# Rotary half of the attention scores: zero-padded queries replaced by packed half-array matmuls, with the attention loops of four engines paired

A Trainium2 kernel in raw Bass, reviewed for correctness before it was run.

## The reference

~~~python
import math
import jax, jax.numpy as jnp
from jax import lax
import numpy as np
D_MODEL = 2048
BATCH = 1
SEQ = 512
DEPTH = 1
N_MEM = 256
MEM_HEADS = 4
MEM_HEAD_DIM = 128
MEM_WIDTH = MEM_HEADS * MEM_HEAD_DIM
MLA_HEADS = 8
QK_NOPE = 128
QK_ROPE = 64
V_HEAD = 128
Q_LORA = 512
KV_LORA = 512
ROPE_THETA = 10000.0
MAX_POS_OFFSET = 4096
Q_BLOCK = 128
MLA_WIDTH = MLA_HEADS * V_HEAD
LRU_WIDTH = 1024
LRU_BLOCKS = 8
LRU_BLOCK_DIM = LRU_WIDTH // LRU_BLOCKS
CONV_WIDTH = 4
CONV_PAD_LEFT = 2
LRU_C = 8.0
MIX_WIDTH = MLA_WIDTH + LRU_WIDTH
SPLIT_CQ = Q_LORA
SPLIT_CKV = SPLIT_CQ + KV_LORA
SPLIT_KPE = SPLIT_CKV + QK_ROPE
SPLIT_LRUX = SPLIT_KPE + LRU_WIDTH
IN_WIDTH = SPLIT_LRUX + LRU_WIDTH
PEER_HEADS = 8
N_KEYS = 128
N_EXPERTS = N_KEYS * N_KEYS
PEER_QUERY = 256
PEER_HALF = PEER_QUERY // 2
PEER_TOPK = 16
TOKEN_BLOCK = 128
DN_ALPHA = (2.0 * DEPTH) ** 0.25
DN_BETA = (8.0 * DEPTH) ** -0.25
LN_EPS = 1e-5
RMS_EPS = 1e-6
kernel_name = "hybrid_mla_rglru_peer_encoder"
def layer_norm(x, g, b):
    xf = x.astype(jnp.float32)
    mu = jnp.mean(xf, axis=-1, keepdims=True)
    var = jnp.mean(jnp.square(xf - mu), axis=-1, keepdims=True)
    return ((xf - mu) * lax.rsqrt(var + LN_EPS)).astype(x.dtype) * g + b
def rms_norm(x, g):
    xf = x.astype(jnp.float32)
    return (xf * lax.rsqrt(jnp.mean(xf * xf, axis=-1, keepdims=True) + RMS_EPS)).astype(x.dtype) * g
def rope_tables(positions, dtype):
    inv_freq = ROPE_THETA ** (-jnp.arange(0, QK_ROPE, 2, dtype=jnp.float32) / QK_ROPE)
    ang = positions.astype(jnp.float32)[..., None] * inv_freq
    return jnp.cos(ang).astype(dtype), jnp.sin(ang).astype(dtype)
def apply_rope(t, cos, sin):
    t1, t2 = jnp.split(t, 2, axis=-1)
    return jnp.concatenate([t1 * cos - t2 * sin, t2 * cos + t1 * sin], axis=-1)
def mla_attention(c_q, c_kv, k_pe, cos, sin, q_norm_g, w_uq, kv_norm_g, w_ukv):
    B, S, _ = c_q.shape
    q = (rms_norm(c_q, q_norm_g) @ w_uq).reshape(B, S, MLA_HEADS, QK_NOPE + QK_ROPE)
    q_nope = q[..., :QK_NOPE]
    q_pe = apply_rope(q[..., QK_NOPE:], cos[:, :, None, :], sin[:, :, None, :])
    kv = (rms_norm(c_kv, kv_norm_g) @ w_ukv).reshape(B, S, MLA_HEADS, QK_NOPE + V_HEAD)
    k_nope = kv[..., :QK_NOPE]
    v = kv[..., QK_NOPE:]
    k_rot = apply_rope(k_pe, cos, sin)
    scale = (QK_NOPE + QK_ROPE) ** -0.5
    nb = S // Q_BLOCK
    def to_blocks(t):
        return t.reshape(B, nb, Q_BLOCK, *t.shape[2:]).swapaxes(0, 1)
    def attend(blk):
        qn, qp = blk
        s = (jnp.einsum('bqhd,bkhd->bhqk', qn, k_nope)
             + jnp.einsum('bqhr,bkr->bhqk', qp, k_rot))
        p = jax.nn.softmax(s.astype(jnp.float32) * scale, axis=-1).astype(v.dtype)
        return jnp.einsum('bhqk,bkhd->bqhd', p, v)
    o = lax.map(attend, (to_blocks(q_nope), to_blocks(q_pe)))
    return o.swapaxes(0, 1).reshape(B, S, MLA_WIDTH)
def centred_depthwise_conv(x, w, b):
    S = x.shape[1]
    xp = jnp.pad(x, ((0, 0), (CONV_PAD_LEFT, CONV_WIDTH - 1 - CONV_PAD_LEFT), (0, 0)))
    out = b + xp[:, 0:S] * w[0]
    for k in range(1, CONV_WIDTH):
        out = out + xp[:, k:k + S] * w[k]
    return out
def rg_lru(xc, wa, ba, wx, bx, lam, reverse):
    B, S, _ = xc.shape
    xb = xc.reshape(B, S, LRU_BLOCKS, LRU_BLOCK_DIM)
    r = jax.nn.sigmoid(jnp.einsum('bsni,nij->bsnj', xb, wa).reshape(B, S, LRU_WIDTH) + ba)
    i = jax.nn.sigmoid(jnp.einsum('bsni,nij->bsnj', xb, wx).reshape(B, S, LRU_WIDTH) + bx)
    log_a = -LRU_C * r.astype(jnp.float32) * jax.nn.softplus(-lam.astype(jnp.float32))
    a = jnp.exp(log_a)
    b_in = jnp.sqrt(-jnp.expm1(2.0 * log_a)) * (i * xc).astype(jnp.float32)
    def combine(e1, e2):
        a1, b1 = e1
        a2, b2 = e2
        return a1 * a2, a2 * b1 + b2
    _, h = lax.associative_scan(combine, (a, b_in), axis=1, reverse=reverse)
    return h.astype(xc.dtype)
def memory_cross_attention(x, mem, wq, wk, wv, wo):
    B, S, _ = x.shape
    M = mem.shape[1]
    q = (x @ wq).reshape(B, S, MEM_HEADS, MEM_HEAD_DIM)
    k = (mem @ wk).reshape(B, M, MEM_HEADS, MEM_HEAD_DIM)
    v = (mem @ wv).reshape(B, M, MEM_HEADS, MEM_HEAD_DIM)
    s = jnp.einsum('bshd,bmhd->bhsm', q, k).astype(jnp.float32) * (MEM_HEAD_DIM ** -0.5)
    p = jax.nn.softmax(s, axis=-1).astype(v.dtype)
    o = jnp.einsum('bhsm,bmhd->bshd', p, v).reshape(B, S, MEM_WIDTH)
    return o @ wo
def peer_ffn(x, w_pq, sub_keys1, sub_keys2, peer_u, peer_v):
    B, S, D = x.shape
    T = B * S
    xt = x.reshape(T, D)
    q = (xt @ w_pq).reshape(T, PEER_HEADS, PEER_QUERY)
    s1 = jnp.einsum('thd,nd->thn', q[..., :PEER_HALF], sub_keys1).astype(jnp.float32)
    s2 = jnp.einsum('thd,nd->thn', q[..., PEER_HALF:], sub_keys2).astype(jnp.float32)
    v1, i1 = lax.top_k(s1, PEER_TOPK)
    v2, i2 = lax.top_k(s2, PEER_TOPK)
    cand_s = (v1[..., :, None] + v2[..., None, :]).reshape(T, PEER_HEADS, PEER_TOPK * PEER_TOPK)
    cand_i = (i1[..., :, None] * N_KEYS + i2[..., None, :]).reshape(T, PEER_HEADS, PEER_TOPK * PEER_TOPK)
    top_s, pos = lax.top_k(cand_s, PEER_TOPK)
    idx = jnp.take_along_axis(cand_i, pos, axis=-1)
    gate = jax.nn.softmax(top_s, axis=-1).astype(x.dtype)
    nb = T // TOKEN_BLOCK
    def experts(blk):
        xb, ib, gb = blk
        u_sel = jnp.take(peer_u, ib, axis=0)
        act = jax.nn.gelu(jnp.einsum('thkd,td->thk', u_sel, xb), approximate=False) * gb
        v_sel = jnp.take(peer_v, ib, axis=0)
        return jnp.einsum('thk,thkd->td', act, v_sel)
    out = lax.map(experts, (xt.reshape(nb, TOKEN_BLOCK, D),
                            idx.reshape(nb, TOKEN_BLOCK, PEER_HEADS, PEER_TOPK),
                            gate.reshape(nb, TOKEN_BLOCK, PEER_HEADS, PEER_TOPK)))
    return out.reshape(B, S, D)
def setup_inputs(seed: int = 0) -> dict:
    key = jax.random.key(seed)
    ks = iter(jax.random.split(key, 48))
    def nrm(shape, scale):
        return jax.random.normal(next(ks), shape, jnp.float32) * scale
    def gain(shape):
        return 1.0 + nrm(shape, 0.02)
    L = DEPTH
    x = nrm((BATCH, SEQ, D_MODEL), 1.0)
    mem = nrm((BATCH, N_MEM, D_MODEL), 1.0)
    offsets = jax.random.randint(next(ks), (BATCH, 1), 0, MAX_POS_OFFSET, dtype=jnp.int32)
    positions = offsets + jnp.arange(SEQ, dtype=jnp.int32)[None, :]
    in_ln_g = gain((D_MODEL,))
    in_ln_b = nrm((D_MODEL,), 0.02)
    w_in = nrm((L, D_MODEL, IN_WIDTH), D_MODEL ** -0.5)
    q_norm_g = gain((L, Q_LORA))
    w_uq = nrm((L, Q_LORA, MLA_HEADS * (QK_NOPE + QK_ROPE)), Q_LORA ** -0.5)
    kv_norm_g = gain((L, KV_LORA))
    w_ukv = nrm((L, KV_LORA, MLA_HEADS * (QK_NOPE + V_HEAD)), KV_LORA ** -0.5)
    conv_w = nrm((L, CONV_WIDTH, LRU_WIDTH), CONV_WIDTH ** -0.5)
    conv_b = nrm((L, LRU_WIDTH), 0.02)
    lru_wa = nrm((L, 2, LRU_BLOCKS, LRU_BLOCK_DIM, LRU_BLOCK_DIM), LRU_BLOCK_DIM ** -0.5)
    lru_ba = nrm((L, 2, LRU_WIDTH), 0.02)
    lru_wx = nrm((L, 2, LRU_BLOCKS, LRU_BLOCK_DIM, LRU_BLOCK_DIM), LRU_BLOCK_DIM ** -0.5)
    lru_bx = nrm((L, 2, LRU_WIDTH), 0.02)
    a0 = jax.random.uniform(next(ks), (L, 2, LRU_WIDTH), jnp.float32, 0.9, 0.999)
    s0 = a0 ** (1.0 / LRU_C)
    lru_lambda = jnp.log(s0) - jnp.log1p(-s0)
    attn_out_g = gain((L, MLA_WIDTH))
    lru_out_g = gain((L, LRU_WIDTH))
    w_out = nrm((L, MIX_WIDTH, D_MODEL), DN_BETA * MIX_WIDTH ** -0.5)
    ln1_g = gain((L, D_MODEL))
    ln1_b = nrm((L, D_MODEL), 0.02)
    w_mq = nrm((L, D_MODEL, MEM_WIDTH), D_MODEL ** -0.5)
    w_mk = nrm((L, D_MODEL, MEM_WIDTH), D_MODEL ** -0.5)
    w_mv = nrm((L, D_MODEL, MEM_WIDTH), D_MODEL ** -0.5)
    w_mo = nrm((L, MEM_WIDTH, D_MODEL), DN_BETA * MEM_WIDTH ** -0.5)
    ln2_g = gain((L, D_MODEL))
    ln2_b = nrm((L, D_MODEL), 0.02)
    w_pq = nrm((L, D_MODEL, PEER_HEADS * PEER_QUERY), D_MODEL ** -0.5)
    sub_keys1 = nrm((L, N_KEYS, PEER_HALF), PEER_HALF ** -0.5)
    sub_keys2 = nrm((L, N_KEYS, PEER_HALF), PEER_HALF ** -0.5)
    peer_u = nrm((L, N_EXPERTS, D_MODEL), D_MODEL ** -0.5)
    peer_v = nrm((L, N_EXPERTS, D_MODEL), DN_BETA)
    ln3_g = gain((L, D_MODEL))
    ln3_b = nrm((L, D_MODEL), 0.02)
    return {
        "x": x, "mem": mem, "positions": positions,
        "in_ln_g": in_ln_g, "in_ln_b": in_ln_b,
        "w_in": w_in, "q_norm_g": q_norm_g, "w_uq": w_uq, "kv_norm_g": kv_norm_g, "w_ukv": w_ukv,
        "conv_w": conv_w, "conv_b": conv_b,
        "lru_wa": lru_wa, "lru_ba": lru_ba, "lru_wx": lru_wx, "lru_bx": lru_bx, "lru_lambda": lru_lambda,
        "attn_out_g": attn_out_g, "lru_out_g": lru_out_g, "w_out": w_out,
        "ln1_g": ln1_g, "ln1_b": ln1_b,
        "w_mq": w_mq, "w_mk": w_mk, "w_mv": w_mv, "w_mo": w_mo,
        "ln2_g": ln2_g, "ln2_b": ln2_b,
        "w_pq": w_pq, "sub_keys1": sub_keys1, "sub_keys2": sub_keys2,
        "peer_u": peer_u, "peer_v": peer_v,
        "ln3_g": ln3_g, "ln3_b": ln3_b,
    }
def reference(x, mem, positions, in_ln_g, in_ln_b, w_in, q_norm_g, w_uq, kv_norm_g, w_ukv,
              conv_w, conv_b, lru_wa, lru_ba, lru_wx, lru_bx, lru_lambda,
              attn_out_g, lru_out_g, w_out, ln1_g, ln1_b,
              w_mq, w_mk, w_mv, w_mo, ln2_g, ln2_b,
              w_pq, sub_keys1, sub_keys2, peer_u, peer_v, ln3_g, ln3_b):
    cos, sin = rope_tables(positions, x.dtype)
    x = layer_norm(x, in_ln_g, in_ln_b)
    for l in range(DEPTH):
        h = x @ w_in[l]
        c_q = h[..., :SPLIT_CQ]
        c_kv = h[..., SPLIT_CQ:SPLIT_CKV]
        k_pe = h[..., SPLIT_CKV:SPLIT_KPE]
        lru_x = h[..., SPLIT_KPE:SPLIT_LRUX]
        lru_gate = h[..., SPLIT_LRUX:]
        y_attn = mla_attention(c_q, c_kv, k_pe, cos, sin, q_norm_g[l], w_uq[l], kv_norm_g[l], w_ukv[l])
        xc = centred_depthwise_conv(lru_x, conv_w[l], conv_b[l])
        h_fwd = rg_lru(xc, lru_wa[l, 0], lru_ba[l, 0], lru_wx[l, 0], lru_bx[l, 0], lru_lambda[l, 0], False)
        h_bwd = rg_lru(xc, lru_wa[l, 1], lru_ba[l, 1], lru_wx[l, 1], lru_bx[l, 1], lru_lambda[l, 1], True)
        y_lru = (h_fwd + h_bwd) * jax.nn.gelu(lru_gate)
        y_mix = jnp.concatenate([rms_norm(y_attn, attn_out_g[l]), rms_norm(y_lru, lru_out_g[l])], axis=-1)
        x = layer_norm(DN_ALPHA * x + y_mix @ w_out[l], ln1_g[l], ln1_b[l])
        y_mem = memory_cross_attention(x, mem, w_mq[l], w_mk[l], w_mv[l], w_mo[l])
        x = layer_norm(DN_ALPHA * x + y_mem, ln2_g[l], ln2_b[l])
        y_ffn = peer_ffn(x, w_pq[l], sub_keys1[l], sub_keys2[l], peer_u[l], peer_v[l])
        x = layer_norm(DN_ALPHA * x + y_ffn, ln3_g[l], ln3_b[l])
    return x
_drawn_inputs = setup_inputs
def setup_inputs(seed=0):
    import zlib
    import numpy as np
    out = dict(_drawn_inputs(seed))
    spreads = {}
    factors = {'q_norm_g': 2.681,
     'lru_ba': 5.804,
     'lru_bx': 4.269,
     'attn_out_g': 2.675,
     'ln3_g': 8.077,
     'ln3_b': 8.147,
     'lru_out_g': 3.074}
    for name, (base, spread) in spreads.items():
        noise = np.random.default_rng([zlib.crc32(name.encode()), seed]).standard_normal(out[name].shape)
        drawn = base * np.exp(spread * noise) if base else spread * noise
        out[name] = __import__('jax').numpy.asarray(drawn.astype(out[name].dtype))
    for name, factor in factors.items():
        out[name] = (out[name] * factor).astype(out[name].dtype)
    return out
~~~

## The kernel before

This version passed the check below.

Parts that the change does not touch are left out, as marked.

~~~python
import math
from contextlib import ExitStack
import numpy as np
import concourse.bass as bass
from concourse import mybir
F32 = mybir.dt.float32
I32 = mybir.dt.int32
U32 = mybir.dt.uint32
ALU = mybir.AluOpType
ACT = mybir.ActivationFunctionType
AX = mybir.AxisListType.X
P = 128
D = 2048
S = 512
NB = S // P
KT = D // P
MEM = 256
MH = 4
HEADS = 8
NOPE = 128
ROPE = 64
LORA = 512
LW = 1024
NL = LW // P
PH = 8
NK = 128
TOPK = 16
HK = PH * TOPK
HALVES = 2 * PH
CQ, CKV, KPE, LRUX = 512, 1024, 1088, 2112
ALPHA = 2.0 ** 0.25
LN_EPS = 1e-5
RMS_EPS = 1e-6
ATT_SCALE = (NOPE + ROPE) ** -0.5
MEM_SCALE = 128.0 ** -0.5
TW = 1024
NW = 8
BANK = 512
ARENA = 53184
C_CONVW, C_CONVB, C_BA, C_BX, C_LAM, C_QG, C_KVG, C_AG, C_LG, C_FREQ, C_SIGN = 0, 32, 40, 56, 72, 88, 92, 96, 104, 112, 113
NCOL = 114
TWO_PI_A = 6.28125
TWO_PI_B = float(np.float32(round((2 * math.pi - TWO_PI_A) * 2 ** 20) / 2 ** 20))
TWO_PI_C = float(2 * math.pi - TWO_PI_A - TWO_PI_B)
ROUND = 12582912.0
PAIRS = HEADS // 2
OUT_BANK = 2
def score_bank(m):
    return 3 + m % 3
def turn_bank(m):
# ... lines 51 to 53 left out
QUAD = [0, 1, 2, 3]
KEY_BANKS = [6, 4, 6, 6]
VALUE_BANK = [6, 0]
DB = 2
DT = DB * P
ET = 4
CH = 2 * TOPK
HC = 2
TG = 32
PW = 2 * TW
SLOTS = 4
TILES = [40, 32, 32, 24]
FIRST = [sum(TILES[:g]) for g in range(4)]
GCAP = max(TILES)
U_AHEAD = 4
PQ_AFTER = [2, 5, 8, 11]
TURN_AFTER = 17
ONEHOT_FROM = 19
RSTEPS = 2 * HK // 4
HALVES_BEFORE = 37
ROWS_BEFORE = HALVES_BEFORE // 2 + 1
POSITIONS = sum(TILES) - TILES[0] + sum(TILES)
# ... lines 76 to 78 left out
ROUTE_POS = {8: 2, 15: 3}
W_UNITS = ([f"mix0.{h}.{c}" for h in range(2) for c in QUAD] + ["mix2.0a", "b0.q", "mix2.0", "mix2.1a"]
           + [f"b0.wo{c}" for c in QUAD] + ["mix2.1", "b0.pq0", "b0.pq1", "mix231.2", "mix231.3", "mix31.0", "mix31.1", "b0.pq2", "d.q", "b0.pq3a", "b0.pq3"] + [f"d.wo{c}" for c in QUAD]
           + ["b1.q", "d.pq0", "d.pq1a"] + [f"b1.wo{c}" for c in QUAD] + ["d.pq1", "d.pq2", "d.pq3"])
PART_UNITS = {"mix2.0a": 3, "mix2.0": 1, "mix2.1a": 1, "mix2.1": 3,
# ... lines 84 to 100 left out
GATES_AFTER = {q: 2 * sum(1 for k in range(2 * RSTEPS) if half_pos(k) < weigh_pos(q - 2)) + 5 for q in range(5, NK // 8)}
# ... lines 102 to 112 left out
PE_STEPS = ([f"b0.x1T{q}" for q in QUAD] + ["b0.qT", "b0.sc", "b0.pT", "b0.pv"] + [f"b0.x2T{q}" for q in QUAD]
# ... lines 114 to 121 left out
PE_AT = {n: k + 1 for k, n in enumerate(PE_STEPS)}
ACT_STEPS = ([f"b0.x1T{q}" for q in QUAD] + ["b0.q", "b0.qT", "b0.exp", "b0.pT", "b0.pv"]
# ... lines 124 to 126 left out
             + [f"b1.x1T{q}" for q in QUAD] + ["b1.q"] + [f"d.x2T{g}" for g in range(4)] + ["b1.qT"]
             + [f"d.x2T{g}" for g in range(4, 8)] + ["b1.exp", "d.pq0", "b1.pT", "d.key0.0", "d.key0.1", "b1.pv"]
             + ["d.pq1", "d.key1.0", "d.key1.1", "d.pq2", "d.key2.0", "d.key2.1"] + [f"b1.x2T{q}" for q in QUAD]
             + ["d.pq3", "d.key3.0", "d.key3.1"] + [f"b1.{n}{c}" for c in QUAD for n in ("pq", "pqT", "key")])
ACT_AT = {n: k + 1 for k, n in enumerate(ACT_STEPS)}
DVE_STEPS = ([f"mix0.{c}" for c in QUAD] + ["ln1_0", "b0.max", "b0.prob", "mix2.0"]
             + [f"b0.wo{c}" for c in QUAD] + ["b0.x2", "mix2.1"]
             + [f"mix{b}.{c}" for c in (2, 3) for b in (2, 3, 1)] + ["ln1_2"]
             + [f"mix{b}.{c}" for c in (0, 1) for b in (3, 1)] + ["ln1_3", "ln1_1", "d.max0", "d.max1", "d.prob0", "d.prob1"]
             + [f"d.wo{c}.{tb}" for c in QUAD for tb in range(DB)] + ["d.x2_0", "d.x2_1", "b1.max", "b1.prob"]
             + [f"b1.wo{c}" for c in QUAD] + ["b1.x2"])
DVE_AT = {n: k + 1 for k, n in enumerate(DVE_STEPS)}
GELU_AT = [16 * k for k in range(1, 4)]
U2_FROM = 2 * HALVES_BEFORE + 6
V2_FROM = 2 * HALVES_BEFORE + 30
EARLY = (0, 16)
MORE_U, MORE_V = (26, 2 * HALVES_BEFORE - 22), (22, 2 * HALVES_BEFORE - 26)
def buffer_turns(times):
    last, turns = {}, []
    for r in range(4 * RSTEPS):
        open_now = [e for e in range(len(times)) if any(a <= r < b for a, b in times[e])]
        e = min(open_now, key=lambda k: last.get(k, -1))
        turns.append((e, last.get(e)))
        last[e] = r
    return turns
ALWAYS = (0, 4 * RSTEPS)
U_TURNS = buffer_turns([[ALWAYS], [ALWAYS], [MORE_U, (U2_FROM, 4 * RSTEPS)], [EARLY]])
V_TURNS = buffer_turns([[ALWAYS], [ALWAYS], [(V2_FROM, 4 * RSTEPS)], [MORE_V], [EARLY]])
U2_LATE = min(r for r in range(U2_FROM, 4 * RSTEPS) if U_TURNS[r][0] == 2)
U_MORE_LAST = max(r for r in range(U2_FROM) if U_TURNS[r][0] == 2)
V_MORE_LAST = max(r for r in range(V2_FROM) if V_TURNS[r][0] == 3)
# ... lines 158 to 161 left out
class InOrder:
# ... lines 163 to 170 left out
    def enter(self, i, per):
        self.outer.append((self.base + self.k, per))
        self.base, self.k = self.base + self.k + i * per, 0
    def leave(self, count):
# ... lines 175 to 177 left out
def build(nc, x, memT, pos, cols_d, w_once, w_mix, w_row, w_feat, wq_pairs, lru_w, keysT, gains, peer_u, peer_v,
          peer_ut, peer_vt, gates_d, out):
    N_ONCE = w_once.shape[0]
    with ExitStack() as ctx:
        def sem(name):
            return ctx.enter_context(nc.semaphore(name))
        base = nc.sbuf_base
        arena = ctx.enter_context(nc.sbuf_tensor("arena", [P, ARENA], F32))
# ... lines 186 to 192 left out
        X = place("X", NB * D, 0)
        A = place("A", KT * S, 8192)
        KN, V = A[:, 0:4096], A[:, 4096:8192]
        Y = place("Y", KT * S, 16384)
        Y4 = Y.rearrange("p (b k t) -> p b k t", b=NB, k=KT)
        MEMT = Y[:, 0:KT * MEM]
        W = place("W", NW * TW, 24576)
        W2 = [W[:, s * PW:(s + 1) * PW] for s in range(SLOTS)]
        KM = place("KM", MH * MEM, 32768)
        VM = place("VM", 2 * 512, 33792)
        C = place("C", 8 * S, 34816)
        GAIN_G, GAIN_B = C[:, 0:D], C[:, D:2 * D]
        SC, SC2, MISC = 38912, 43008, 51712
        at0[0] = SC
        COS, SINS, KR = (place(n, S) for n in ("cos", "sins", "kr"))
        RS = place("rs", S)
        SQ = [place(f"sq{e}", S) for e in range(2)]
        TMP, TMP2 = place("tmp", S), place("tmp2", S)
        assert at0[0] == SC2
        LX = [place(f"lx{e}", S + 4) for e in range(2)]
        XC1 = [place(f"xc{e}", S) for e in range(2)]
        LWT = [place(f"lw{e}", 4 * P) for e in range(2)]
        R_ = [place(f"r{d}", S) for d in range(2)]
        I_ = [place(f"i{d}", S) for d in range(2)]
        D_ = [place(f"d{d}", S) for d in range(2)]
        H_ = [place(f"h{d}", S) for d in range(2)]
        at0[0] = SC2
        WQ = place("wq", 1536)
        QZ = [place("rotary query of even heads", S)]
        QN = [place(f"qn{e}", S) for e in range(2)]
        QC = place("query times cos", S)
        PM = [place(f"pm{e}", S) for e in range(4)]
        PT = place("pt", 4 * S)
        QZ.append(place("rotary query of odd heads", S))
        assert at0[0] <= MISC
        UB = [place("u0", D, 8192), place("u1", D, 10240), place("u2", D, SC2),
              GAIN_G]
        VB = [place("v0", D, 12288), place("v1", D, 16384), place("v2", D, SC2 + 2 * D),
              place("v3", D, SC2 + D), GAIN_B]
        ACC = place("acc", D, 14336)
        ACC1 = X[:, 0:D]
        XTD = place("xT dense", DB * D, 18432)
        SCR1 = place("dense scratch", 2048, 22528)
        QTD, OTD = SCR1[:, 0:1024], SCR1[:, 1024:2048]
        QF = [SCR1[:, e * 1024:(e + 1) * 1024] for e in range(2)]
        OH = [SCR1[:, e * 1024:(e + 1) * 1024] for e in range(2)]
        G = place("g", GCAP * DT, 32768)
        XT = place("xT", D, SC)
        PR, PRT = place("pr", 1024), place("prT", 1024)
        QB = [PR[:, e * 512:(e + 1) * 512] for e in range(2)]
        QT, OT = PRT[:, 0:512], PRT[:, 512:1024]
        assert at0[0] == SC2 and 32768 + GCAP * DT <= SC2
        GAIN1_G, GAIN1_B = place("gain1 g", D, SC2), place("gain1 b", D)
        GAIN3_G, GAIN3_B = place("gain3 g", D, SC), place("gain3 b", D)
        DPR, DPRT = place("dense probs", 2048, SC2), place("dense probs T", 2048)
        WS = place("gate staging", NK * TG, SC2)
        WD = [SCR1, place("gates of tiles", 2048, SC2 + D)]
        SKR = place("key scores", 4 * 512)
        SK = [SKR[:, e * 512:(e + 1) * 512] for e in range(4)]
        CAND = place("cand", CH * TOPK)
        EQ = CAND
        TV = place("top values", 2 * CH)
        TI = place("top index", 2 * CH, dt=U32)
        TIF = place("top index as float", 2 * CH)
        CP = place("chosen places", CH, dt=U32)
        CA = place("first part", CH, dt=U32)
        CB = place("second part", CH, dt=U32)
        CAF, CBF = place("caf", CH), place("cbf", CH)
        S1, S2 = place("s1", CH), place("s2", CH)
        CV, GATE = place("chosen sums", HK), place("gate", HK)
        IDX = place("idx", DB * HK, dt=I32)
# ... lines 264 to 267 left out
        IDENT = place("ident", P)
        ONES = place("ones", P)
        IOTA = place("iota", NK)
        C4 = place("c4", 16)
        SM = place("small", 256)
        DOT = [place(f"dot{e}", 4) for e in range(2)]
        GEL = [place(f"gel{e}", 4) for e in range(2)]
        AV = [place(f"act{e}", 4) for e in range(2)]
        TB = arena[:, at0[0]:at0[0] + 3 * DT]
        assert at0[0] + 3 * DT <= ARENA
        COLS = place("cols", NCOL)
        KEYS = place("keys", 2 * NK)
        STATS, MV, RSTD, NEWTON = SM[:, 0:24], SM[:, 24:26], SM[:, 26:27], SM[:, 27:28]
        GS, GR = SM[:, 48:50], SM[:, 56:58]
        STATS3 = [SM[:, 112 + 24 * e:136 + 24 * e] for e in range(2)]
        MV3, RSTD3, NEWTON3 = SM[:, 200:204], SM[:, 204:206], SM[:, 206:208]
        LM = [SM[:, 64 + 16 * k:80 + 16 * k] for k in range(6)]
        MX, NMX, RSUM, RINV = ([SM[:, 64 + 16 * u + 4 * k:68 + 16 * u + 4 * k] for u in range(3)] for k in range(4))
# ... lines 286 to 289 left out
        ps = ctx.enter_context(nc.psum_tensor("ps", [P, 8, BANK], F32))
# ... lines 291 to 316 left out
        r_mm = sem("r_mm")
        xbank_free, gbank_free, rbank_free = sem("xbank_free"), sem("gbank_free"), sem("rbank_free")
        conv_done, lru_done, u_ready = sem("conv_done"), sem("lru_done"), sem("u_ready")
        tanh_done, lam_abs, lam_exp = sem("tanh_done"), sem("lam_abs"), sem("lam_exp")
        angle, rope_tab = sem("angle"), sem("rope_tab")
        l2_ev = sem("l2_ev")
        rms_sq, rms_added, rms_sum = sem("rms_sq"), sem("rms_added"), sem("rms_sum")
        rms_mm, rms_done = sem("rms_mm"), sem("rms_done")
        kr_done = sem("kr_done")
        kv_ev = sem("kv_ev")
        wq_full = sem("wq_full")
        qpe_mm, qn_mm, qn_ev, qr_done = sem("qpe_mm"), sem("qn_mm"), sem("qn_ev"), sem("qr_done")
        qz_set, qpe_read = sem("qz_set"), sem("qpe_read")
        s_mm, nmx_done, exp_done, p_done = sem("s_mm"), sem("nmx_done"), sem("exp_done"), sem("p_done")
        t_mm, pt_ev, pv_mm, o_ev = sem("t_mm"), sem("pt_ev"), sem("pv_mm"), sem("o_ev")
        wb_full = [sem(f"wb_full{s}") for s in range(SLOTS)]
        wb_used = sem("wb_used")
        steps_mm, steps_ev, steps_dv = sem("steps_mm"), sem("steps_ev"), sem("steps_dv")
        u_full = [sem(f"u_full{e}") for e in range(4)]
        v_full = [sem(f"v_full{e}") for e in range(5)]
        u_free, v_free = sem("u_free"), sem("v_free")
        gel_done, act_done = sem("gel_done"), sem("act_done")
        sk_free, idx_ready, top_done, gate_exp, gated = (sem(n) for n in ("sk_free", "idx_ready", "top_done", "gate_exp", "gated"))
        tb_mm, tb_ev = sem("tb_mm"), sem("tb_ev")
        hots_ready, oh_mm = sem("hots_ready"), sem("oh_mm")
# ... lines 342 to 350 left out
        def _(sp):
# ... lines 352 to 368 left out
            sp.dma_start(KEYS, keysT).then_inc(keys_in, 16)
            sp.dma_start(TMP.bitcast(I32), pos.partition_broadcast(P)).then_inc(pos_in, 16)
            with sp.Fori(2, N_ONCE // NW) as i:
                for s in range(NW):
# ... lines 373 to 381 left out
            def pair(src, unit):
# ... lines 383 to 389 left out
                at[0] += 1
                assert at[0] <= W_AT[unit] and at[0] > W_AT[unit] - pairs_of(unit), (unit, at)
            def pairs(src, first, count, unit):
                for k in range(first, first + count):
                    pair(src[k], unit)
            MQ, MO, PQ = 0, 4, 8
# ... lines 396 to 434 left out
            def beside(p):
# ... lines 436 to 447 left out
                for g in range(4):
                    if p == start + 2 * TILES[g] + SLOTS and g == 2:
                        sp.wait_ge(wb_used, W_AT[f"V2.3.{TILES[2] // ET - 1}"])
                        sp.dma_start(GAIN3_G, gains[6:7, :].partition_broadcast(P)).then_inc(gain3_in, 16)
# ... lines 452 to 454 left out
            for g in range(4):
                for t in range(U_AHEAD if g == 1 else 0, TILES[g]):
                    pair(peer_ut[FIRST[g] + t], f"U{g}.{t}")
                    if g == 0 and t in PQ_AFTER:
                        c = PQ_AFTER.index(t)
                        pairs(w_row, PQ + 4 * c, 4, f"b1.pq{c}")
                    beside(p)
# ... lines 462 to 476 left out
            for b in (2, 3):
                for half in range(2):
                    sp.wait_ge(y_ready, 2 * b + half - 1)
                    cols = slice(half * D // 2, (half + 1) * D // 2)
                    sp.dma_start(out[b * P:(b + 1) * P, cols], xrow(b)[:, cols]).then_inc(y_out, 16)
            sp.wait_ge(y_out, 16 * 6)
        @block.gpsimd
        def _(pool):
# ... lines 485 to 487 left out
                pool.memset(LX[e], 0.0).then_inc(consts_set, 1)
            pool.iota(IOTA, pattern=[[1, NK]], base=0, channel_multiplier=0,
                      allow_small_or_imprecise_dtypes=True).then_inc(consts_set, 1)
            pool.wait_ge(consts_set, 5)
            pool.affine_select(out=IDENT, in_=IDENT, compare_op=ALU.not_equal, fill=1.0, base=0,
                               pattern=[[-1, P]], channel_multiplier=1).then_inc(consts2_set, 1)
            for n in range(NL):
                if n >= 2:
                    pool.wait_ge(r_mm, n - 1)
                pool.dma_start(LWT[n % 2], lru_w[n]).then_inc(lw_full[n % 2], 16)
            pool.wait_ge(lru_done, NL + 1)
            pool.dma_start(WQ, wq_pairs[0]).then_inc(wq_full, 16)
            for e in range(2):
                pool.memset(QZ[e], 0.0).then_inc(qz_set, 1)
            for hp in range(1, PAIRS):
                pool.wait_ge(qn_mm, 2 * hp)
                pool.dma_start(WQ, wq_pairs[hp]).then_inc(wq_full, 16)
            pool.wait_ge(qn_mm, HEADS)
            pool.dma_start(GAIN_G, gains[4:5, :].partition_broadcast(P)).then_inc(gain2_in, 16)
            pool.dma_start(GAIN_B, gains[5:6, :].partition_broadcast(P)).then_inc(gain2_in, 16)
            pool.wait_ge(pv_mm, HEADS)
            pool.dma_start(GAIN1_G, gains[2:3, :].partition_broadcast(P)).then_inc(gain1_in, 16)
            pool.dma_start(GAIN1_B, gains[3:4, :].partition_broadcast(P)).then_inc(gain1_in, 16)
            def load_gates(q):
                pool.wait_ge(g_ready, q - 1)
                pool.dma_start(WD[q % 2].rearrange("p (g n) -> p g n", g=DT // TG),
# ... lines 514 to 559 left out
        def _(pe):
# ... lines 561 to 607 left out
            with pe.Fori(0, NL // 2) as i:
# ... lines 609 to 611 left out
                for e in range(2):
# ... lines 613 to 617 left out
                    for q in range(4):
                        last = pe.matmul(bank(4 + q), LWT[e][:, q * P:(q + 1) * P], XC1[e], start=True, stop=True)
                    last.then_inc(r_mm, 1)
            t += 8 * (NL // 2)
            pe.wait_ge(xbank_free, NL + 2)
            pe.wait_ge(gbank_free, NL + 2)
            def sum_over_features(n, b):
                pe.wait_ge(rms_sum, n)
                pe.matmul(bank(b), ONES, TMP2, start=True, stop=True).then_inc(rms_mm, 1)
            for j in range(8):
                if j == 4:
# ... lines 629 to 640 left out
            for hh in range(HEADS // 2):
                if hh >= 2:
                    pe.wait_ge(kv_ev, 2 * hh - 2)
                tile_wait(t)
                for e in range(2):
# ... lines 646 to 653 left out
            pe.wait_ge(kr_done, 1)
            def query(hp, k):
                part = (2, 0, 1)[k]
                if k == 0:
# ... lines 658 to 663 left out
                else:
                    pe.wait_ge(qpe_read, hp + 1)
                for i in range(4):
                    last = pe.matmul(bank(query_bank(hp, k)), WQ[:, part * 512 + i * P:part * 512 + (i + 1) * P],
                                     C[:, (4 + i) * S:(5 + i) * S], start=(i == 0), stop=(i == 3))
                last.then_inc(qn_mm if k else qpe_mm, 1)
            def all_values(half, t):
                for j in range(2):
# ... lines 672 to 677 left out
                    last.then_inc(w_used, 1)
            query(0, 0)
            query(0, 1)
            pe.wait_ge(kv_ev, 8)
            all_values(0, t)
            query(0, 2)
            pe.wait_ge(kv_ev, 12)
            all_values(1, t + 2)
            t += 4
            def scores(m):
                hp, n = m // 8, m % 8
                e, qb = n // 4, n % 4
                if m == 1 or m == 2:
                    pe.wait_ge(kv_ev, 12 + m)
                if m >= 3:
                    pe.wait_ge(exp_done, m - 2)
                if n % 4 == 0:
                    pe.wait_ge(qr_done, 2 * hp + e + 1)
                    pe.wait_ge(qn_ev, 2 * hp + e + 1)
                to = bank(score_bank(m))
                pe.matmul(to, QN[e][:, qb * P:(qb + 1) * P], KN[:, (2 * hp + e) * S:(2 * hp + e + 1) * S],
                          start=True, stop=False)
                pe.matmul(to, QZ[e][:, qb * P:(qb + 1) * P], KR, start=False, stop=True).then_inc(s_mm, 1)
            def turn(m):
                pe.wait_ge(p_done, m + 1)
                if m < 2:
                    pe.wait_ge(kv_ev, 15 + m)
                else:
                    pe.wait_ge(pt_ev, m - 1)
                for k in range(4):
                    last = pe.transpose(ps[:, turn_bank(m), k * P:(k + 1) * P], PM[m % 4][:, k * P:(k + 1) * P], IDENT)
                last.then_inc(t_mm, 1)
            def values(hp, e):
                h = 2 * hp + e
                pe.wait_ge(pt_ev, 4 * h + 4)
                if h:
                    pe.wait_ge(o_ev, h)
                for k in range(4):
                    last = pe.matmul(bank(OUT_BANK), V[:, k * 1024 + h * P:k * 1024 + (h + 1) * P],
                                     PT[:, k * S:(k + 1) * S], start=(k == 0), stop=(k == 3))
                last.then_inc(pv_mm, 1)
            for hp in range(PAIRS):
                for n in range(8):
                    m = 8 * hp + n
                    scores(m)
                    if n == 2 and hp:
                        values(hp - 1, 1)
                    if n == 6:
                        values(hp, 0)
                    if m >= 2:
                        turn(m - 2)
                    if hp + 1 < PAIRS and n in (3, 4, 7):
                        query(hp + 1, (3, 4, 7).index(n))
            assert t == N_ONCE
            order, at = [], [0]
            def did(ins, name):
                ins.then_inc(steps_mm, 1)
                order.append(name)
            def evicted(name):
                pe.wait_ge(steps_ev, ACT_AT[name])
            def told(name):
                pe.wait_ge(steps_dv, DVE_AT[name])
            def wpair():
                n = at[0]
                pe.wait_ge(wb_full[(n + 1) % SLOTS], 16 * (n // SLOTS + 1))
                return W2[(n + 1) % SLOTS]
            def used(ins, unit):
                ins.then_inc(wb_used, 1)
                at[0] += 1
                assert at[0] <= W_AT[unit] and at[0] > W_AT[unit] - pairs_of(unit), (unit, at)
            def mix_block(b, k, j, w):
                for i in range(4):
# ... lines 750 to 759 left out
            def mix2(c, first, count, part=""):
                told(f"mix0.{c}")
                mix([2], [c], first, count, f"mix2.{c}{part}")
            def turned(src, k, name):
                for i in range(4):
                    last = pe.transpose(ps[:, k, i * P:(i + 1) * P], src[:, i * P:(i + 1) * P], IDENT)
# ... lines 766 to 774 left out
            def b_queries(b):
                told(f"ln1_{b}")
                for q in QUAD:
                    turned(X[:, b * D + q * 512:b * D + (q + 1) * 512], 4 + q, f"b{b}.x1T{q}")
                evicted(f"b{b}.x1T3")
                from_xt(4, f"b{b}.q")
            def b_scores(b):
                evicted(f"b{b}.q")
                turned(QB[0], 5, f"b{b}.qT")
                evicted(f"b{b}.qT")
                for h in range(MH):
                    last = pe.matmul(ps[:, 6 + h // 2, (h % 2) * MEM:(h % 2 + 1) * MEM],
                                     QT[:, h * P:(h + 1) * P], KM[:, h * MEM:(h + 1) * MEM], start=True, stop=True)
                did(last, f"b{b}.sc")
            def b_probs(b):
# ... lines 790 to 792 left out
                did(last, f"b{b}.pT")
            def b_values(b, to):
                evicted(f"b{b}.pT")
                for h in range(MH):
                    for m in range(2):
                        last = pe.matmul(ps[:, to, h * P:(h + 1) * P], VM[:, m * 512 + h * P:m * 512 + (h + 1) * P],
                                         PRT[:, (2 * h + m) * P:(2 * h + m + 1) * P], start=(m == 0), stop=(m == 1))
                did(last, f"b{b}.pv")
# ... lines 801 to 808 left out
            def b_x2(b):
                told(f"b{b}.x2")
                for q in QUAD:
                    turned(X[:, b * D + q * 512:b * D + (q + 1) * 512], 4 + q, f"b{b}.x2T{q}")
            def b_pq(b, c):
                evicted(f"b{b}.x2T3")
                from_xt(4 + c % 2, f"b{b}.pq{c}")
            def b_pq_turned(b, c):
                evicted(f"b{b}.pq{c}")
                turned(QB[c % 2], 6, f"b{b}.pqT{c}")
            def b_keys(b, c):
                evicted(f"b{b}.pqT{c}")
                for k in range(4):
                    last = pe.matmul(ps[:, 7, k * P:(k + 1) * P], QT[:, k * P:(k + 1) * P],
                                     KEYS[:, (k % 2) * NK:(k % 2 + 1) * NK], start=True, stop=True)
                did(last, f"b{b}.key{c}")
            def d_turned(name, told_by, half):
# ... lines 826 to 1055 left out
        def _(act):
# ... lines 1057 to 1126 left out
            for hh in range(HEADS // 2):
                act.wait_ge(w_used, 66 + hh + 1)
                for h in (2 * hh, 2 * hh + 1):
                    evict(KN[:, h * S:(h + 1) * S], bank(4 + h % 4)).then_inc(kv_ev, 1)
            def query(hp, e):
                act.wait_ge(qn_mm, 2 * hp + e + 1)
                evict(QN[e], bank(query_bank(hp, e + 1))).then_inc(qn_ev, 1)
            for half in range(2):
                query(0, half)
                act.wait_ge(w_used, 70 + 2 * half + 2)
                for b in range(NB):
                    evict(V[:, b * 1024 + half * 512:b * 1024 + (half + 1) * 512], bank(4 + b)).then_inc(kv_ev, 1)
            def exp(m):
                act.wait_ge(nmx_done, m + 1)
                if m >= 4:
                    act.wait_ge(t_mm, m - 3)
                act.activation(PM[m % 4], bank(score_bank(m)), ACT.Exp, bias=NM2[m % 4], scale=ATT_SCALE,
                               accum_out=RSM2[m % 4]).then_inc(exp_done, 1)
            def turned(m):
                act.wait_ge(t_mm, m + 1)
                qb = m % 4
                evict(PT.rearrange("p (k s) -> p k s", k=4)[:, :, qb * P:(qb + 1) * P],
                      bank(turn_bank(m)).rearrange("p (k s) -> p k s", k=4)).then_inc(pt_ev, 1)
            def output(hp, e):
                act.wait_ge(pv_mm, 2 * hp + e + 1)
                evict(feature(2 * hp + e), by_block(bank(OUT_BANK))).then_inc(o_ev, 1)
            def attention_square(k):
                act.wait_ge(o_ev, k + 1)
                square(16 + k, feature(k))
            for hp in range(PAIRS):
                for n in range(8):
                    m = 8 * hp + n
                    if hp and n == 0:
                        query(hp, 1)
                    if hp + 1 < PAIRS and n == 5:
                        query(hp + 1, 0)
                    exp(m)
                    if n == 2 and hp:
                        output(hp - 1, 1)
                    if n == 6:
                        output(hp, 0)
                    if m >= 2:
                        turned(m - 2)
                    if hp == PAIRS - 1 and n >= 3:
                        attention_square(n - 3)
            turned(8 * PAIRS - 2)
            attention_square(5)
            turned(8 * PAIRS - 1)
            attention_square(6)
            output(PAIRS - 1, 1)
            attention_square(7)
            order = []
            def did(ins, name):
                ins.then_inc(steps_ev, 1)
                order.append(name)
            def product(name):
                if name in W_AT:
                    act.wait_ge(wb_used, W_AT[name])
                else:
                    act.wait_ge(steps_mm, PE_AT[name])
            def turned(b, name):
                for q in QUAD:
                    product(f"b{b}.{name}{q}")
                    did(evict(XT[:, q * 512:(q + 1) * 512], bank(4 + q)), f"b{b}.{name}{q}")
            def queries(b):
                turned(b, "x1T")
                product(f"b{b}.q")
                did(evict(QB[0], bank(4)), f"b{b}.q")
# ... lines 1195 to 1261 left out
            def dense_probs_turned(tb):
                product(f"d.pT{tb}")
                did(evict(DPRT.rearrange("p (n t) -> p n t", n=8)[:, :, tb * P:(tb + 1) * P],
                          two_banks(2 * tb).rearrange("p (n t) -> p n t", n=8)), f"d.pT{tb}")
            queries(0)
            queries_turned(0)
            exps("b0.max", PR, 6, 0, "b0.exp")
            probs_turned(0)
            values_of(0)
# ... lines 1271 to 1361 left out
            turn = two_banks(4)
            evict(TB, turn[:, 0:3 * DT]).then_inc(tb_ev, 1)
            gelu_rows()
            t = ONEHOT_FROM // 2 * 2 - 2
# ... lines 1366 to 1404 left out
        def _(dve):
# ... lines 1406 to 1448 left out
            dve.wait_ge(pos_in, 16)
            link(dve.tensor_copy(RS, TMP.bitcast(I32)))
            link(dve.tensor_scalar(RS, RS, col(C_FREQ), None, ALU.mult))
            link(dve.tensor_scalar(COS, RS, 1.0 / (2 * math.pi), ROUND, ALU.mult, ALU.add))
            link(dve.tensor_scalar(COS, COS, ROUND, None, ALU.subtract))
            for part in (TWO_PI_A, TWO_PI_B, TWO_PI_C):
                link(dve.scalar_tensor_tensor(out=RS, in0=COS, scalar=-part, in1=RS, op0=ALU.mult, op1=ALU.add))
            link(dve.tensor_scalar(RS, RS, 3.1415925, -3.1415925, ALU.min, ALU.max))
            link(dve.scalar_tensor_tensor(out=COS, in0=RS, scalar=-1.0, in1=RS, op0=ALU.mult, op1=ALU.max))
            dve.tensor_scalar(COS, COS, -1.0, math.pi / 2, ALU.mult, ALU.add).then_inc(angle, 1)
            dve.wait_ge(consts_set, 5)
# ... lines 1460 to 1497 left out
            def swapped(src):
                half = ROPE // 2
                for k in range(4):
                    to, frm = k * half, (k ^ 1) * half
                    last = dve.tensor_tensor(TMP[to:to + half, :], src[frm:frm + half, :], SINS[to:to + half, :], ALU.mult)
                return last
            def swapped_part(src, k):
                half = ROPE // 2
                to, frm = k * half, (k ^ 1) * half
                return dve.tensor_tensor(TMP[to:to + half, :], src[frm:frm + half, :], SINS[to:to + half, :], ALU.mult)
            def rms_add(first, r):
                dve.wait_ge(rms_sq, r + 1)
                link(dve.tensor_tensor(TMP2, SQ[first % 2] if r == first + 1 else TMP2, SQ[r % 2], ALU.add))
                dve.sem_inc(rms_added, 2 if r == first + 1 else 1)
            def rms_scale(n, b, count, gains_at, region):
                dve.sem_inc(rms_sum, 1)
                dve.wait_ge(rms_mm, n)
                link(dve.tensor_scalar(TMP2, bank(b), 1.0 / (count * P), RMS_EPS, ALU.mult, ALU.add))
                rsqrt(RS, TMP2, TMP)
                for k in range(count):
                    r = region[k]
# ... lines 1519 to 1521 left out
            def rms(n, first, b, count, gains_at, region):
                for r in range(first + 1, first + count):
                    rms_add(first, r)
                rms_scale(n, b, count, gains_at, region)
            dve.wait_ge(rope_tab, 1)
# ... lines 1527 to 1529 left out
            dve.wait_ge(w_used, 66)
            dve.tensor_tensor(KR, bank(1), COS, ALU.mult)
            link(swapped(bank(1)))
            dve.tensor_tensor(KR, KR, TMP, ALU.add).then_inc(kr_done, 1)
            rms(3, 12, 3, 4, C_QG, [by_block(C[:, k * S:(k + 1) * S]) for k in range(4, 8)])
            def rotate_first(hp):
                dve.wait_ge(qpe_mm, hp + 1)
                src = bank(query_bank(hp, 0))
                dve.tensor_tensor(QC, src, COS, ALU.mult)
                for k in range(2):
                    swapped_part(src, k)
            def rotate_second(hp):
                src = bank(query_bank(hp, 0))
                swapped_part(src, 2)
                link(swapped_part(src, 3))
                dve.sem_inc(qpe_read, 1)
            def rotated(e):
                here = slice(e * ROPE, (e + 1) * ROPE)
                dve.tensor_tensor(QZ[e][here, :], QC[here, :], TMP[here, :], ALU.add).then_inc(qr_done, 1)
            def row_max(m):
                dve.wait_ge(s_mm, m + 1)
                link(dve.tensor_reduce(MX2[m % 4], bank(score_bank(m)), AX, ALU.max))
                dve.tensor_scalar(NM2[m % 4], MX2[m % 4], -ATT_SCALE, None, ALU.mult).then_inc(nmx_done, 1)
            def attention_probs(m):
                dve.wait_ge(exp_done, m + 1)
                link(dve.reciprocal(RI2[m % 4], RSM2[m % 4]))
                dve.tensor_scalar(PM[m % 4], PM[m % 4], RI2[m % 4], None, ALU.mult).then_inc(p_done, 1)
            dve.wait_ge(qz_set, 2)
            rotate_first(0)
            rotate_second(0)
            rotated(0)
            rotated(1)
            for hp in range(PAIRS):
                for n in range(8):
                    m = 8 * hp + n
                    row_max(m)
                    if hp and n == 0:
                        rotated(1)
                    if hp + 1 < PAIRS:
                        if n == 4:
                            rotate_first(hp + 1)
                        if n == 5:
                            rotate_second(hp + 1)
                        if n == 6:
                            rotated(0)
                    attention_probs(m)
                    if hp == PAIRS - 1 and n >= 4:
                        rms_add(16, 16 + n - 3)
            for r in range(21, 24):
                rms_add(16, r)
            rms_scale(4, 7, 8, C_AG, [feature(k) for k in range(8)])
            order = []
            def did(ins, name):
                ins.then_inc(steps_dv, 1)
                order.append(name)
            def add_mix(b, c, k, unit):
                dve.wait_ge(wb_used, W_AT[unit])
                xs = X[:, b * D + c * 512:b * D + (c + 1) * 512]
                did(dve.scalar_tensor_tensor(out=xs, in0=xs, scalar=ALPHA, in1=bank(k), op0=ALU.mult, op1=ALU.add),
                    f"mix{b}.{c}")
            def add_memory(b, c, k, unit, name):
# ... lines 1591 to 1598 left out
            def biggest(k, u, scored, name):
                dve.wait_ge(steps_mm, PE_AT[scored])
                link(dve.tensor_reduce(MX[u], ps[:, k:k + 2, :].rearrange("p a (c m) -> p (a c) m", m=MEM), AX, ALU.max))
                did(dve.tensor_scalar(NMX[u], MX[u], -MEM_SCALE, None, ALU.mult), name)
            def probs(pr, u, exped, name):
# ... lines 1604 to 1607 left out
            def top16(src, width, vals, idxs, count):
                for half in range(2):
                    def at(t, n):
                        return t[:, n * TOPK + half * 8:n * TOPK + half * 8 + 8]
                    for n in range(count):
                        last = dve.max(at(vals, n), src[:, n * width:(n + 1) * width])
                    link(last, dve_tick)
                    for n in range(count):
# ... lines 1616 to 1633 left out
            def best_pairs(b, c):
# ... lines 1635 to 1645 left out
                iota = IOTA[:, 0:TOPK].unsqueeze(1).unsqueeze(1).broadcast_to(shape)
                here = slice((b % 2) * HK + c * CH, (b % 2) * HK + (c + 1) * CH)
                numbers = (S1, S2) if b < 2 else (S1D[:, here], S2D[:, here])
                for half, place_f in ((0, CAF), (1, CBF)):
                    link(dve.tensor_tensor(four(EQ), place_f.rearrange("p (h k) -> p h k", k=TOPK).unsqueeze(3)
# ... lines 1651 to 1654 left out
                if b < 2:
                    dve.scalar_tensor_tensor(out=IDX[:, here], in0=S1, scalar=float(NK), in1=S2, op0=ALU.mult,
                                             op1=ALU.add).then_inc(idx_ready, 1)
            def gates(n, b, c):
# ... lines 1659 to 1900 left out
def kernel(**a):
# ... lines 1902 to 1962 left out
    args = [nc.dram_tensor(k, v.shape, mybir.dt.from_np(v.dtype), kind="ExternalInput").ap() for k, v in arrays.items()]
    out = nc.dram_tensor("y", (S, D), F32, kind="ExternalOutput").ap()
    gates_d = nc.dram_tensor("dense_gates", (DT // TG, P, NK * TG), F32, kind="Internal").ap()
# ... lines 1966 to 1969 left out
~~~

## The change

The zero-padded rotary query buffers are replaced by packed ones. Partitions 0–63 hold the even query blocks and partitions 64–127 the odd ones, so two 64-row rotary matmuls can use separate halves of the PE array and write separate score banks. The rotary keys already stand in both partition halves, so each half multiplies its own copy. PE, ScalarE, VectorE and the query prefetch now step through query blocks in pairs, and the zeroing memsets and their semaphore are dropped.

~~~diff
--- before.py
+++ after.py
@@ -217,14 +217,14 @@
         D_ = [place(f"d{d}", S) for d in range(2)]
         H_ = [place(f"h{d}", S) for d in range(2)]
         at0[0] = SC2
         WQ = place("wq", 1536)
-        QZ = [place("rotary query of even heads", S)]
+        QP = [place("rotary queries of even heads", 2 * P)]
         QN = [place(f"qn{e}", S) for e in range(2)]
         QC = place("query times cos", S)
         PM = [place(f"pm{e}", S) for e in range(4)]
         PT = place("pt", 4 * S)
-        QZ.append(place("rotary query of odd heads", S))
+        QP.append(place("rotary queries of odd heads", 2 * P))
         assert at0[0] <= MISC
         UB = [place("u0", D, 8192), place("u1", D, 10240), place("u2", D, SC2),
               GAIN_G]
         VB = [place("v0", D, 12288), place("v1", D, 16384), place("v2", D, SC2 + 2 * D),
@@ -325,9 +325,9 @@
         kr_done = sem("kr_done")
         kv_ev = sem("kv_ev")
         wq_full = sem("wq_full")
         qpe_mm, qn_mm, qn_ev, qr_done = sem("qpe_mm"), sem("qn_mm"), sem("qn_ev"), sem("qr_done")
-        qz_set, qpe_read = sem("qz_set"), sem("qpe_read")
+        qpe_read = sem("qpe_read")
         s_mm, nmx_done, exp_done, p_done = sem("s_mm"), sem("nmx_done"), sem("exp_done"), sem("p_done")
         t_mm, pt_ev, pv_mm, o_ev = sem("t_mm"), sem("pt_ev"), sem("pv_mm"), sem("o_ev")
         wb_full = [sem(f"wb_full{s}") for s in range(SLOTS)]
         wb_used = sem("wb_used")
@@ -496,10 +496,8 @@
                     pool.wait_ge(r_mm, n - 1)
                 pool.dma_start(LWT[n % 2], lru_w[n]).then_inc(lw_full[n % 2], 16)
             pool.wait_ge(lru_done, NL + 1)
             pool.dma_start(WQ, wq_pairs[0]).then_inc(wq_full, 16)
-            for e in range(2):
-                pool.memset(QZ[e], 0.0).then_inc(qz_set, 1)
             for hp in range(1, PAIRS):
                 pool.wait_ge(qn_mm, 2 * hp)
                 pool.dma_start(WQ, wq_pairs[hp]).then_inc(wq_full, 16)
             pool.wait_ge(qn_mm, HEADS)
@@ -686,19 +684,22 @@
             t += 4
             def scores(m):
                 hp, n = m // 8, m % 8
                 e, qb = n // 4, n % 4
-                if m == 1 or m == 2:
-                    pe.wait_ge(kv_ev, 12 + m)
-                if m >= 3:
-                    pe.wait_ge(exp_done, m - 2)
                 if n % 4 == 0:
                     pe.wait_ge(qr_done, 2 * hp + e + 1)
                     pe.wait_ge(qn_ev, 2 * hp + e + 1)
-                to = bank(score_bank(m))
-                pe.matmul(to, QN[e][:, qb * P:(qb + 1) * P], KN[:, (2 * hp + e) * S:(2 * hp + e + 1) * S],
-                          start=True, stop=False)
-                pe.matmul(to, QZ[e][:, qb * P:(qb + 1) * P], KR, start=False, stop=True).then_inc(s_mm, 1)
+                for r in range(2):
+                    if m + r == 1 or m + r == 2:
+                        pe.wait_ge(kv_ev, 12 + m + r)
+                    if m + r >= 3:
+                        pe.wait_ge(exp_done, m + r - 2)
+                    pe.matmul(bank(score_bank(m + r)), QN[e][:, (qb + r) * P:(qb + r + 1) * P],
+                              KN[:, (2 * hp + e) * S:(2 * hp + e + 1) * S], start=True, stop=False)
+                for r in range(2):
+                    half = slice(r * ROPE, (r + 1) * ROPE)
+                    pe.matmul(bank(score_bank(m + r)), QP[e][half, qb // 2 * P:(qb // 2 + 1) * P], KR[half, :],
+                              start=False, stop=True).then_inc(s_mm, 1)
             def turn(m):
                 pe.wait_ge(p_done, m + 1)
                 if m < 2:
                     pe.wait_ge(kv_ev, 15 + m)
@@ -716,19 +717,20 @@
                     last = pe.matmul(bank(OUT_BANK), V[:, k * 1024 + h * P:k * 1024 + (h + 1) * P],
                                      PT[:, k * S:(k + 1) * S], start=(k == 0), stop=(k == 3))
                 last.then_inc(pv_mm, 1)
             for hp in range(PAIRS):
-                for n in range(8):
+                for n in range(0, 8, 2):
                     m = 8 * hp + n
                     scores(m)
                     if n == 2 and hp:
                         values(hp - 1, 1)
                     if n == 6:
                         values(hp, 0)
                     if m >= 2:
                         turn(m - 2)
-                    if hp + 1 < PAIRS and n in (3, 4, 7):
-                        query(hp + 1, (3, 4, 7).index(n))
+                        turn(m - 1)
+                    if hp + 1 < PAIRS and n in (0, 4, 6):
+                        query(hp + 1, (0, 4, 6).index(n))
             assert t == N_ONCE
             order, at = [], [0]
             def did(ins, name):
                 ins.then_inc(steps_mm, 1)
@@ -1153,23 +1155,26 @@
             def attention_square(k):
                 act.wait_ge(o_ev, k + 1)
                 square(16 + k, feature(k))
             for hp in range(PAIRS):
-                for n in range(8):
+                for n in range(0, 8, 2):
                     m = 8 * hp + n
                     if hp and n == 0:
                         query(hp, 1)
-                    if hp + 1 < PAIRS and n == 5:
+                    if hp + 1 < PAIRS and n == 6:
                         query(hp + 1, 0)
                     exp(m)
+                    exp(m + 1)
                     if n == 2 and hp:
                         output(hp - 1, 1)
                     if n == 6:
                         output(hp, 0)
                     if m >= 2:
                         turned(m - 2)
-                    if hp == PAIRS - 1 and n >= 3:
-                        attention_square(n - 3)
+                        turned(m - 1)
+                    if hp == PAIRS - 1:
+                        for k in range(max(n - 3, 0), max(n - 1, 0)):
+                            attention_square(k)
             turned(8 * PAIRS - 2)
             attention_square(5)
             turned(8 * PAIRS - 1)
             attention_square(6)
@@ -1544,38 +1549,44 @@
                 link(swapped_part(src, 3))
                 dve.sem_inc(qpe_read, 1)
             def rotated(e):
                 here = slice(e * ROPE, (e + 1) * ROPE)
-                dve.tensor_tensor(QZ[e][here, :], QC[here, :], TMP[here, :], ALU.add).then_inc(qr_done, 1)
+                cos_part, sin_part = (v.rearrange("p (j r t) -> p j r t", j=2, r=2) for v in (QC[here, :], TMP[here, :]))
+                for r in range(2):
+                    to = QP[e][r * ROPE:(r + 1) * ROPE, :].rearrange("p (j t) -> p j t", j=2)
+                    last = dve.tensor_tensor(to, cos_part[:, :, r, :], sin_part[:, :, r, :], ALU.add)
+                last.then_inc(qr_done, 1)
             def row_max(m):
                 dve.wait_ge(s_mm, m + 1)
                 link(dve.tensor_reduce(MX2[m % 4], bank(score_bank(m)), AX, ALU.max))
                 dve.tensor_scalar(NM2[m % 4], MX2[m % 4], -ATT_SCALE, None, ALU.mult).then_inc(nmx_done, 1)
             def attention_probs(m):
                 dve.wait_ge(exp_done, m + 1)
                 link(dve.reciprocal(RI2[m % 4], RSM2[m % 4]))
                 dve.tensor_scalar(PM[m % 4], PM[m % 4], RI2[m % 4], None, ALU.mult).then_inc(p_done, 1)
-            dve.wait_ge(qz_set, 2)
             rotate_first(0)
             rotate_second(0)
             rotated(0)
             rotated(1)
             for hp in range(PAIRS):
-                for n in range(8):
+                for n in range(0, 8, 2):
                     m = 8 * hp + n
                     row_max(m)
+                    row_max(m + 1)
                     if hp and n == 0:
                         rotated(1)
                     if hp + 1 < PAIRS:
+                        if n == 2:
+                            rotate_first(hp + 1)
                         if n == 4:
-                            rotate_first(hp + 1)
-                        if n == 5:
                             rotate_second(hp + 1)
                         if n == 6:
                             rotated(0)
                     attention_probs(m)
+                    attention_probs(m + 1)
                     if hp == PAIRS - 1 and n >= 4:
                         rms_add(16, 16 + n - 3)
+                        rms_add(16, 16 + n - 2)
             for r in range(21, 24):
                 rms_add(16, r)
             rms_scale(4, 7, 8, C_AG, [feature(k) for k in range(8)])
             order = []
~~~

## The check

The check is the build for the chip, then a run in the instruction-level simulator with its race detector on. The run must end, and the outputs must be finite and agree with the reference within bounds. The ways it can end:

A. it passes
B. a data race: two accesses to the same memory (SBUF, PSUM or DRAM) that nothing orders, a PSUM bank conflict among them
C. a semaphore race: a wait that different increments can meet, or an increment or clear that is not ordered with a wait and can change what the wait sees
D. deadlock or hang: instructions wait on each other for ever, whether the build finds the cycle, the simulator stops, or the run times out
E. NaN or inf turns up in an output or on the way
F. wrong values: finite, but they differ from the reference by more than the check allows
G. a read of memory that was never written or still holds another tile's data, or an access out of bounds
H. the build refuses the kernel: no space, an operand or instruction that the hardware rules do not allow, or a check of the builder such as low-precision accumulation
I. the chip stops the program with an error

## The review, before the run

**Layout.** `rotated(e)` reads `QC[here]` and `TMP[here]` as `(j r t)`, so token block 2j+r goes to `QP[e]`, partition half r, columns j·128 onward. `scores(m)` has even `qb` and reads `QP[e][half, qb // 2 * P:...]`, which is block `qb + r`. All 128×256 elements are written, so nothing unset is read.

The old code multiplied even heads by KR rows 0–63 and odd heads by rows 64–127. `swapped` treats both halves alike, so either half serves either head.

**Operand rules.** The two SBUF inputs of the add start on the same partition; only the output moves by 64. Each rotary matmul has both operands starting at partition 0 or 64, the row-tile rule in the Trainium skill's "TensorE: Matmul & The Clock Gate".

**Accumulation groups.** Two groups are open at once, in banks `3 + m % 3` and `3 + (m+1) % 3`, which always differ. By the skill's PSUM page a start clears only its own bank's bits. The two row tiles of one pair also never share a bank.

**Score banks.** Block m+r waits for `exp_done` ≥ m+r-2, so exp(m+r-3) has left that bank. For m=0, r=1 waits for `kv_ev` 13. For m=2, r=0 waits for 14 and r=1 for `exp_done` 1.

**Deadlock, pair at m.**
- PE needs exp(m-2) for scores, then `p_done` m and `pt_ev` m-2 for `turn(m-1)`. All come from the other engines' trip m-2.
- `exp(m+1)` needs `t_mm` ≥ m-2, which is `turn(m-3)` in PE trip m-2.
- `values(hp, 0)` at n=6 needs `pt_ev` 8hp+4, given by ScalarE at n=4. `values(hp-1, 1)` at n=2 needs 8hp, given at n=0.

**PT reuse.** `output` waits for `pv_mm` and still precedes `turned` of the next head's first block, at n=2 and n=6.

**Query prefetch.**
- `query(hp+1, 0)` moves to n=0. Its WQ load needs `qn_mm` 2hp+2, already reached.
- `rotate_first` runs at n=2 and `rotate_second` at n=4. `query(hp+1, 2)` at n=6 needs `qpe_read` hp+2, which VectorE gives without needing anything later from PE.
- ScalarE's `query(hp+1, 0)` at n=6 follows PE's k=1 query at n=4. By then exp(8hp+5) proves that the readers of QN[0] are finished.

**Least trusted place.** The bodies of `query_bank` and the waits for k=0 and k=1 are not shown, and k=0 now runs three blocks earlier. `query_bank` takes `hp`, so banks 0 and 1 probably alternate. Then k=0 reuses the bank of the previous even query, and `scores(8hp)` has already waited for `qn_ev` 2hp+1. k=1 reuses the odd query's bank, and `scores(8hp+4)` has waited for 2hp+2. The move is then safe even without an explicit wait.

**QP, QC and TMP.**
- `rotated(0)` at n=6 follows `s_mm` 8hp+8, after the last read of QP[0].
- `rotated(1)` at n=0 follows `s_mm` 8hp+2, after the previous pair's odd head.
- QC is overwritten at n=2, after `rotated(1)` and several `link`s.
- `qr_done` counts 1, 2, 3, 4 against 2hp+e+1. The increment on the second add covers the first, since VectorE is in order.

**Removed `qz_set`.** VectorE reaches QP after `qpe_mm`, which follows `wq_full`, issued after `pool.wait_ge(lru_done, NL + 1)`. The reused LRU memory is therefore still ordered. QN and QC already used this chain.

**Space.** The region shrinks from 8192 to 7680 columns. GAIN1 loads now cover part of PM[1], but only after `pv_mm` 8, when `turn(31)` is done.

**Squares.** ScalarE does squares 0; 1, 2; 3, 4 in the last pair's loop, then 5–7. VectorE adds 17, 18; 19, 20; then 21–23. SQ alternates: square 18 needs add 17, which needs only square 17, so there is no cycle.

**Tail.** The loops still end with turn 29, so the code after them starts from the same state.

**Numerics.** Only products with zero are dropped.

Chances: A 86%, B 4%, C 1%, D 3%, E 1%, F 2%, G 1%, H 2%, I 0%.

Forecast: A

## The result

The version passed the check. It also gave the right result on a Trainium2 chip.

## Why

Both kernels passed the check, and the new one also gave the right result on a chip. No run with a part left out is shown, so the slips below are reasoned from the code and not run.

**Layout.** `rotated(e)` views 512 tokens as `"p (j r t) -> p j r t", j=2, r=2` and writes blocks 0 and 2 to partitions 0–63 and blocks 1 and 3 to partitions 64–127. `scores(m)` runs with even `qb` and reads `QP[e][half, qb // 2 * P:(qb // 2 + 1) * P]`, which is block `qb + r`. Viewing the tokens as `(r j t)` instead would have given block 1 the queries of block 2: finite but wrong scores.

**Keys.** Every head now uses both halves of `KR`. The old kernel used only half e for heads of parity e, so its pass did not show that the halves are interchangeable. The new result agrees within the check's bounds, which fits equal copies. The weights that fill both halves are not printed.

**Score banks.** Blocks m and m+1 use `3 + m % 3` and `3 + (m+1) % 3`, always different. Block m+1 reuses the bank of m-2. `pe.wait_ge(exp_done, m + r - 2)` with r=1 asks for m-1 exponentials, so exp(m-2) has read that bank. Had the wait stayed at m-2 for both rows, the matmul could have overwritten scores that exp(m-2) was still reading. At the start, m=1 waits for `kv_ev` 13 and m=2 for 14, as before.

**Pairing.** In trip m, PE issues `scores(m)`, then `turn(m - 2)` and `turn(m - 1)`. `turn(m-1)` needs `p_done` m and `pt_ev` m-2, both given in the other engines' trip m-2. `exp(m+1)` needs `t_mm` m-2, given by `turn(m-3)` in PE's trip m-2. None of these waits points to a later trip.

The values matmuls show how narrow this is. In trip n=6, `values(hp, 0)` waits for `pt_ev` 8hp+4, whose last increment is `turned(8hp+3)` in ScalarE's trip n=4. Moved to n=4, it would stand before `turn(8hp+3)` in PE's own order and would wait for a copy that needs that turn: a deadlock.

**PT.** `output(hp - 1, 1)` and `output(hp, 0)` stand before the two `turned` calls of their trip and wait for `pv_mm`. The old probabilities are therefore consumed before the next head's first block overwrites `PT`. The `t_mm` wait in `turned` points the same way: in PE's order the `values` matmuls stand before the two `turn` calls of that trip, so `output` is not the sole thing that orders the overwrite.

**Query buffers.** `rotated(0)` at n=6 follows `row_max(8hp+7)`, so every read of `QP[0]` for this pair is over. `rotated(1)` at n=0 follows `row_max(8hp+1)`, after the previous pair's odd head. `rotate_first(hp + 1)` moved to n=2 and so stays behind `rotated(1)`; at n=0 before it, the upper half of `QC`, which `rotated(1)` still has to read, would have been lost. Only the second add carries `qr_done`, so its total stays 2hp+e+1.

**Dropped memsets.** All of `QP` is written, because both r and both j are covered. The lost `qz_set` wait did not carry the ordering against LRU memory alone: `rotate_first(0)` waits for `qpe_mm`, PE needs `WQ` first, and `WQ` loads after `pool.wait_ge(lru_done, NL + 1)`.

**Not settled by the text.** `query_bank` and the waits for k=0 and k=1 are left out. If two banks alternate over the three parts, `scores(8hp)` and `scores(8hp+4)` have already waited for the `qn_ev` values that free them. The pass fits this but does not prove that mapping.

## On a chip

Nothing shown says whether the simulator models two row halves of the array writing one bank at once. The Trainium skill's page "PSUM — Partial Sum Buffer" says that two row tiles writing one bank and quadrant at once raise an error or give silently wrong sums. Here the code gives the two halves different banks, and the chip run gave the right result. How the run would behave over many repeats rests on nothing shown.

## The review in hindsight

The forecast was right. The deciding step was the pair-by-pair trace: "All come from the other engines' trip m-2", together with the bank count "exp(m+r-3) has left that bank". Those two lines close the most likely failures of the regrouping, a cycle between PE and its readers and an early overwrite of a score bank. The check that dropping `qz_set` loses no ordering was also sound, because it followed `qpe_mm` back to `lru_done`.

One step is thinner than it reads. "so either half serves either head" was drawn from `swapped` treating both halves alike. That shows equal arithmetic, not equal key columns in the two halves, nor equal column order in even and odd query heads. In the old kernel the padding zeros alone met rows 64–127 in an even head's product. The weight layout is in lines left out, so the claim rests on the result and on the description of the change, which says that the rotary keys stand in both halves.

The prefetch banks were rightly named as the least trusted place, with the `qn_ev` values that would make them safe.

## What to carry to other kernels

When loops on several engines are regrouped into pairs, recompute each wait for the second member of the pair and place every wait and its increment in code order, trip by trip. A reused bank needs the wait of the block that takes it, not of the pair's first block. When a zeroing memset and its semaphore go away, check that the new buffer is fully written and that another chain of waits still orders its memory. Check that concurrent matmuls on separate row tiles do not write the same PSUM bank and quadrant.
